# A change to a kernel

A Trainium2 kernel in raw Bass. Each change is traced through the code before it is run; then its result is given, and at the end why.

## The inputs

From the reference program:

~~~python
D_MODEL = 1024
BATCH = 1
SEQ = 1024
DEPTH = 2
GRID_W = 64
CTX_LEN = 256
N_MIXERS = 3
N_MOD = 6
EPS = 1e-6
F32 = jnp.float32
GLA_HEADS = 4
GLA_DK = D_MODEL // 2
GLA_DV = D_MODEL
GLA_HK = GLA_DK // GLA_HEADS
GLA_HV = GLA_DV // GLA_HEADS
GLA_GATE_RANK = 16
GLA_TAU = 16.0
GLA_CHUNK = 64
GLA_IN = 2 * GLA_DK + 2 * GLA_DV
MLA_HEADS = 8
MLA_NOPE = 128
MLA_ROPE = 64
MLA_QK = MLA_NOPE + MLA_ROPE
MLA_V = 128
MLA_Q_RANK = 256
MLA_KV_RANK = 128
MLA_IN = MLA_Q_RANK + MLA_KV_RANK + MLA_ROPE
MLA_QBLOCK = 128
ROPE_THETA = 10000.0
SSM_INNER = 2 * D_MODEL
SSM_HEADDIM = 64
SSM_HEADS = SSM_INNER // SSM_HEADDIM
SSM_STATE = 128
SSM_GROUPS = 4
SSM_CONV = 3
SSM_CHUNK = 64
SSM_BC = SSM_GROUPS * SSM_STATE
SSM_XBC = SSM_INNER + 2 * SSM_BC
SSM_IN = SSM_INNER + SSM_XBC + 2 * SSM_HEADS
FFN_HIDDEN = 2816
FFN_CONV = 3
N_GLA = len(range(0, DEPTH, N_MIXERS))
N_MLA = len(range(1, DEPTH, N_MIXERS))
N_SSM = len(range(2, DEPTH, N_MIXERS))
~~~

The reference program's inputs, by name, type and shape:

~~~text
x: float32 [1, 1024, 1024]
c: float32 [1, 1024]
ctx: float32 [1, 256, 1024]
c_ctx: float32 [1024]
ada_w: float32 [2, 1024, 6144]
ada_b: float32 [2, 6144]
norm_mix_w: float32 [2, 1024]
norm_ffn_w: float32 [2, 1024]
ffn_w_up: float32 [2, 1024, 5632]
ffn_conv_w: float32 [2, 3, 5632]
ffn_conv_b: float32 [2, 5632]
ffn_w_down: float32 [2, 2816, 1024]
gla_w_in: float32 [1, 1024, 3072]
gla_w_g1: float32 [1, 2, 1024, 16]
gla_w_g2: float32 [1, 2, 16, 512]
gla_b_g: float32 [1, 2, 512]
gla_norm_w: float32 [1, 256]
gla_w_out: float32 [1, 1024, 1024]
mla_w_in: float32 [1, 1024, 448]
mla_q_a_norm: float32 [1, 256]
mla_w_uq: float32 [1, 256, 1536]
mla_kv_a_norm: float32 [1, 128]
mla_w_ukv: float32 [1, 128, 2048]
mla_q_norm: float32 [1, 192]
mla_k_norm: float32 [1, 192]
mla_w_out: float32 [1, 1024, 1024]
ssm_w_in: float32 [0, 1024, 5184]
ssm_conv_w: float32 [0, 3, 3072]
ssm_conv_b: float32 [0, 3072]
ssm_dt_bias: float32 [0, 2, 32]
ssm_a_log: float32 [0, 2, 32]
ssm_d: float32 [0, 32]
ssm_norm_w: float32 [0, 2048]
ssm_w_out: float32 [0, 2048, 1024]
~~~

## The kernel

This version passes the check below. Parts that the changes do not touch are left out, as marked.

~~~python
import itertools
from contextlib import ExitStack, contextmanager
import numpy as np
import concourse.bass as bass
from concourse import mybir
F32 = mybir.dt.float32
F32R = mybir.dt.float32r
ACT = mybir.ActivationFunctionType
ALU = mybir.AluOpType
AX = mybir.AxisListType
P = 128
D = 1024
KD = D // P
CTX, SEQ = 256, 1024
T = CTX + SEQ
NT = T // P
EPS = 1e-6
BANK = 512
# ... lines 19 to 21 left out
TAU = 16.0
# ... lines 23 to 27 left out
PICKS = 1 + LEVELS - COARSE + 1
PARTS = (0, 3, 5, NKEY)
KPARTS = len(PARTS) - 1
MH, NOPE, ROPE = 8, 128, 64
QK_W = NOPE + ROPE
Q_RANK = 256
FH = 2816
FT = FH // P
ALL = ((0, 256), (256, 512), (768, 512))
# ... lines 37 to 42 stand in the diff
    return ((w_hi, x_hi), (w_hi, x_lo), (w_lo, x_hi))
class Chip:
    def __init__(self, nc, ctx):
        self.nc, self.ctx, self.n = nc, ctx, 0
        self.stage_sems = []
        self.ps = ctx.enter_context(nc.psum_tensor("ps", [P, 8, BANK], F32))
        self.psf = self.ps[:, :, :].rearrange("p b n -> p (b n)")
        self.total = self.at("squares_total", 218, [P, T])
    def at(self, name, kb, shape, dt=F32):
# ... lines 52 to 64 left out
    def sems(self, *names):
        return [self.sem(n) for n in names]
class Modulation:
    FIRST, REST0 = 16, 32
    def __init__(self, c, adaw_d):
        self.c, self.adaw_d = c, adaw_d
        c.mod = c.at("mod", 17, [P, 96, 2])
# ... lines 72 to 77 left out
        self.bias = c.at("adab", 99, [P, 96])
    def dot(self, dve, w, n, j, junk):
        return dve.tensor_tensor_reduce(junk, w, self.cond[:, j, :], 1.0, self.bias[:, n:n + 1],
                                        ALU.mult, ALU.add, self.c.mod[:, n, j:j + 1])
    def first(self, block, x, x_d, cond_d, adab_d, normw_d, ones_d):
# ... lines 83 to 85 left out
        bias_in, cond_in, consts_in, cond_set, mod_set, eps_set = c.sems(
# ... lines 87 to 90 left out
        def _(sp):
            sp.dma_start(self.cond[:, :, :], cond_d.broadcast_to([P, 2, D])).then_inc(cond_in, 16)
            sp.dma_start(self.bias[:, :], adab_d).then_inc(bias_in, 16)
# ... lines 94 to 145 left out
def normalise(c, block, layer, which, x, h_hi, h_lo, kb, first, seqs, total=None, x_in=None, consts_in=None,
# ... lines 147 to 156 left out
    gain_set, squared, added, summed, logged, rstd_set, scaled, hi_set, low_first, lo_set = c.sems(
# ... lines 158 to 167 left out
    def _(act):
        act.preload_act_table_set("natural_log_exp_and_others")
        for k in range(KD if summing else 0):
            if k >= 2:
                act.wait_ge(added, k - 1)
# ... lines 173 to 177 left out
        else:
            act.wait_ge(added, KD)
            act.wait_ge(eps_set, 3)
        act.activation(total[:, span], c.psf[:, pad:pad + n], ACT.Ln, scale=1.0 / D,
                       bias=c.eps[:, :]).then_inc(logged, 1)
        act.wait_ge(logged, 1)
        if first < CTX:
            act.activation(rstd[:, first:CTX], total[:, first:CTX], ACT.Exp, scale=-0.5).then_inc(rstd_set, 1)
        act.activation(latent_rstd, total[:, CTX:T], ACT.Exp, scale=-0.5).then_inc(rstd_set, 1)
        act.wait_ge(gain_set, 1)
        for k in range(KD):
            for q, (a, b, j) in enumerate(seqs):
                act.wait_ge(scaled, ns * k + q + 1)
                act.activation(h_hi[:, k, a:b], wide[:, k % 3, a:b], ACT.Identity,
                               bias=c.mod[:, base + k, j:j + 1]).then_inc(hi_set, 1)
    @block.vector
    def _(dve):
        nj = len(seqs)
        dve.scalar_tensor_tensor(gain[:, :, 0:nj], c.mod[:, base + 8:base + 16, 0:nj], 1.0,
                                 c.normw[:, 2 * layer + which, :].unsqueeze(2).broadcast_to([P, KD, nj]),
                                 ALU.add, ALU.mult).then_inc(gain_set, 1)
        for k in range(KD if summing and x_in is None else 0):
            dve.wait_ge(squared, k + 1)
            if k == 0:
                dve.tensor_copy(total[:, span], wide[:, 0, span]).then_inc(added, 1)
            else:
                dve.wait_ge(added, k)
                dve.tensor_tensor(total[:, span], total[:, span], wide[:, k % 2, span],
                                  ALU.add).then_inc(added, 1)
        def scale(k):
            if k >= 3:
                dve.wait_ge(lo_set, k - 2)
# ... lines 210 to 214 left out
        dve.wait_ge(rstd_set, 2 if first < CTX else 1)
        dve.wait_ge(gain_set, 1)
        scale(0)
        for k in range(KD):
            if k + 1 < KD:
                scale(k + 1)
            for q, (a, b, j) in enumerate(seqs):
# ... lines 222 to 224 left out
                low.then_inc(lo_set if q == ns - 1 else low_first, 1)
    @block.tensor
    def _(pe):
        if x_in is not None:
            pe.wait_ge(consts_in, 48)
            for k in range(KD):
# ... lines 231 to 234 left out
                mm.then_inc(added, 1)
            return
        if summing:
            pe.wait_ge(added, KD)
# ... lines 239 to 246 left out
def place_weights(c, block, w_d, kb, kt, freed):
    raw, w_hi, w_lo = weight_tiles(c, kb, kt)
    w_in, hi_set, split = c.sems("placed_in", "placed_hi_set", "placed_split")
# ... lines 250 to 254 left out
    def _(pool):
        pool.wait_ge(w_in, 16)
        for s in range(2):
# ... lines 258 to 260 left out
            pool.tensor_tensor(w_lo[:, s, :, :], raw[:, s, :, :], w_hi[:, s, :, :].bitcast(F32),
                               ALU.subtract).then_inc(split, 1)
    return raw, w_hi, w_lo
def project(c, block, w_d, tiles, kt, x_hi, x_lo, groups, kb, evacuate, on="scalar", beside=None,
# ... lines 265 to 267 left out
    hi_set, split, done, read, squared, summed = c.sems(
# ... lines 269 to 291 left out
    def _(pool):
        pool.sem_inc(split, 2 + 2 * have)
        with pool.Fori(have, tiles // 2, 1) as i:
            for s in range(2):
# ... lines 296 to 301 left out
                pool.tensor_tensor(w_lo[:, s, :, :], raw[:, s, :, :],
                                   w_hi[:, s, :, :].bitcast(F32), ALU.subtract).then_inc(split, 1)
    @block.tensor
    def _(pe):
# ... lines 306 to 320 left out
        if tokens is not None:
            turn, finished, value = tokens
# ... lines 323 to 332 left out
            for g, (t, m) in enumerate(groups):
                tiles_next = groups[g + 1][1] // P if g + 1 < len(groups) else 0
                for n in range(tiles_next):
                    turn(pe, (t + m) // P + n)
                    if n == 0:
                        pe.wait_ge(finished, value + (t + m) // P * 2)
                    share(g, work[n * len(work) // tiles_next:(n + 1) * len(work) // tiles_next])
                if not tiles_next:
                    pe.wait_ge(finished, value + (t + m) // P * 2)
# ... lines 342 to 368 left out
    def _(eng):
# ... lines 370 to 379 left out
        else:
            _, sq, total = squares
            def add(m, slot):
                eng.wait_ge(squared, m + 1)
                eng.wait_ge(summed, m + 2)
                eng.tensor_tensor(total[:, span], total[:, span], sq[:, slot, span], ALU.add
                                  ).then_inc(summed, 1)
# ... lines 387 to 400 left out
def gla_low_rank(c, block, wg1_d, h_hi, h_lo, g1, kb, psum_read):
# ... lines 402 to 405 left out
    w_in, hi_set, split, done, ones_set, read = c.sems("wg1_in", "wg1_hi_set", "wg1_split", "g1_done",
# ... lines 407 to 411 left out
    def _(pool):
# ... lines 413 to 416 left out
        pool.tensor_tensor(w_lo[:, :, :], raw[:, :, :], w_hi[:, :, :].bitcast(F32),
                           ALU.subtract).then_inc(split, 1)
# ... lines 419 to 430 left out
    def _(act):
        act.wait_ge(done, 1)
        act.wait_ge(ones_set, 1)
        for q in (0, 32):
            act.activation(g1[q:q + RANK, :], c.psf[q:q + RANK, pad:pad + T], ACT.Copy).then_inc(read, 1)
def first_value_weights(c, block, wvr_d, w_read, ring_read):
# ... lines 437 to 440 left out
    w_in, hi_set, split = c.sems("wvr0_in", "wvr0_hi_set", "wvr0_split")
# ... lines 442 to 446 left out
    def _(pool):
# ... lines 448 to 451 left out
        pool.tensor_tensor(w_lo[:, 0, :, :], raw[:, 0, :, :], w_hi[:, 0, :, :].bitcast(F32),
                           ALU.subtract).then_inc(split, 1)
# ... lines 454 to 465 left out
def gla_values(c, wvr_d, vr_d, h_hi, h_lo, modulate, weights, gates, g1, w2_d, tree_d):
# ... lines 467 to 470 left out
    hi_set, split, done, read, small, tree_set = c.sems("wvr_hi_set", "wvr_split", "vr_done", "vr_read", "w2_in",
# ... lines 472 to 474 left out
    g1_copied, gate_done, gate_read, neg_set, exp_set, log_set, lg_set, lgh_set, lg_split = c.sems(
# ... lines 476 to 481 left out
    with c.stage() as block:
# ... lines 483 to 497 left out
        def _(pool):
            pool.sem_inc(split, 3)
            for m in range(1, tiles):
# ... lines 501 to 507 left out
                pool.tensor_tensor(w_lo[:, s, :, :], raw[:, s, :, :],
                                   w_hi[:, s, :, :].bitcast(F32), ALU.subtract).then_inc(split, 1)
# ... lines 510 to 591 left out
        def _(dve):
            for d in range(2):
# ... lines 594 to 602 left out
                dve.tensor_tensor(gates.lg_lo[:, d, :], gates.lg[:, :], gates.lg_hi[:, d, :].bitcast(F32),
                                  ALU.subtract).then_inc(lg_split, 1)
def gla_scan(c, qk, v, o, g1, gates, mask_d, w2_d, vr_d):
# ... lines 606 to 617 left out
    (w2_in, mask_in, v_first, v_rest, g1_copied, gate_done, abs_set, exp_set, log_set, lg_set, lgh_set, lg_split,
     e_done, e_set, q_set, fade_set, k_set, tree_done, turned, kt_set, cleared, picked, o_done, o_added,
     ks_done, s_set) = c.sems(
# ... lines 621 to 646 left out
    with c.stage() as block:
        @block.sync
        def _(sp):
            sp.dma_start(mask[:, :, :], mask_d).then_inc(mask_in, 16)
            for at, sem in ((slice(0, 2), v_first), (slice(2, NT), v_rest)):
# ... lines 652 to 668 left out
        def _(pe):
# ... lines 670 to 673 left out
            def gate(s, d):
# ... lines 675 to 764 left out
        def _(act):
# ... lines 766 to 772 left out
            def keep_output(s, u, chunk):
                d, h = divmod(u, GH)
                act.wait_ge(o_done, s * U + (u + 3))
                act.activation(o[:, bass.ds(chunk[d], 1), h * GDV:(h + 1) * GDV],
                               c.psf[:, O_PS:O_PS + GDV].unsqueeze(1), ACT.Copy).then_inc(o_added, 1)
# ... lines 778 to 787 left out
            def gate_log(s, d):
                act.wait_ge(abs_set, s * 2 + (d + 1))
                act.activation(decayed_log[:, :], decayed_log[:, :], ACT.Exp, scale=-1.0).then_inc(exp_set, 1)
                act.wait_ge(exp_set, s * 2 + (d + 1))
                act.activation(decayed_log[:, :], decayed_log[:, :], ACT.Ln, bias=1.0).then_inc(log_set, 1)
            def gate_high(s, d):
# ... lines 794 to 796 left out
                act.activation(lg_hi[:, d, :], gate_ps, ACT.Copy).then_inc(lgh_set, 1)
            def decay(s, u):
# ... lines 799 to 803 left out
                act.activation(e[:, u % 2, :], c.psf[:, E_PS:E_PS + NBLK * P], ACT.Exp,
                               scale=1.0 / TAU).then_inc(e_set, 1)
# ... lines 806 to 839 left out
        def _(dve):
# ... lines 841 to 850 left out
            def gate_low(s, d):
                dve.wait_ge(lgh_set, s * 2 + (d + 1))
                dve.tensor_tensor(lg_lo[:, d, :], gate_ps, lg_hi[:, d, :].bitcast(F32),
                                  ALU.subtract).then_inc(lg_split, 1)
# ... lines 855 to 914 left out
def gla_finish(c, block, o, y_hi, y_lo, gnorm_d, vr_d):
# ... lines 916 to 922 left out
    small, squared, logged, rs_set, normed, gated, turned, hi_set, lo_set = c.sems(
# ... lines 924 to 939 left out
    def _(act):
        act.preload_act_table_set("natural_log_exp_and_others")
        act.sem_inc(squared, GH)
        def sums(i, s):
            t = i * 2 + s
            act.wait_ge(gated, t + 1)
# ... lines 946 to 955 left out
            act.activation(rs[:, s, :], rs[:, s, :], ACT.Exp, scale=-0.5).then_inc(rs_set, 1)
        def high(i, s):
            t = i * 2 + s
            for half in range(2):
                act.wait_ge(turned, t * 2 + (half + 5))
                act.activation(y_hi[:, 4 * half:4 * half + 4, bass.ds(t * P, P)],
                               c.ps[:, 6 + half, :].rearrange("p (k t) -> p k t", t=P),
                               ACT.Copy).then_inc(hi_set, 1)
        tiles(act, sums, high)
    @block.vector
    def _(dve):
        dve.sem_inc(gated, 2)
        dve.sem_inc(lo_set, 2)
        dve.sem_inc(normed, 2 * GH)
        dve.wait_ge(small, 16)
        def norm(i, s):
# ... lines 972 to 981 left out
            dve.tensor_tensor(y[:, s, :], y[:, s, :], r[:, s, :], ALU.mult).then_inc(gated, 1)
        def low(i, s):
            t = i * 2 + s
            for half in range(2):
                at = slice(4 * half, 4 * half + 4)
                dve.wait_ge(hi_set, t * 2 + (half + 1))
                dve.tensor_tensor(y_lo[:, at, bass.ds(t * P, P)],
                                  c.ps[:, 6 + half, :].rearrange("p (k t) -> p k t", t=P),
                                  y_hi[:, at, bass.ds(t * P, P)].bitcast(F32), ALU.subtract
                                  ).then_inc(lo_set, 1)
        tiles(dve, norm, low)
    def turn(pe, t):
        if t == 0:
            pe.sem_inc(turned, 4)
        pe.wait_ge(gated, t + 3)
        for half in range(2):
            pe.wait_ge(lo_set, t * 2 + (half + 1))
# ... lines 999 to 1003 left out
def ffn(c, block, layer, h_hi, h_lo, resid, groups, seqs, wup_d, conv_d, wdn_d, out_d, ready):
# ... lines 1005 to 1009 left out
    ND = KD * G
    act_hi = c.at("act_hi", 101, [P, 2, T], F32R)
    act_lo = c.at("act_lo", 111, [P, 2, T], F32R)
    y = c.at("conv", 121, [P, 2, T])
    up_raw = c.at("up_raw", 131, [P, 2, KD, P])
    cw = c.at("conv_w", 139, [P, FT * 2 * 4])
# ... lines 1016 to 1018 left out
    dn_hi = c.at("dn_hi", 201, [P, 2, D], F32R)
    dn_lo = c.at("dn_lo", 209, [P, 2, D], F32R)
    (small, dn_in, up_hi_set, up_split, dn_hi_set, dn_split, up_done, u_read, dn_done, added, centred, tap,
     silu_set, mult_set, hi_set, lo_set, tap0) = c.sems(
# ... lines 1023 to 1026 left out
    gate = layer * 48 + 5 * KD
# ... lines 1028 to 1031 left out
    place = [room[j * len(room) // ND] for j in range(ND)]
    in_gate = sum(p < per_half for p in place)
    def u(half):
        return c.psf[:, 3 * half * BANK + pad:3 * half * BANK + pad + n]
    def tiles(eng, body):
        body(eng, 0, 0, False)
        body(eng, 1, 1, True)
        with eng.Fori(1, FT // 2, 1) as i:
# ... lines 1040 to 1042 left out
    def _(sp):
        sp.dma_start(cw[:, :], conv_d).then_inc(small, 16)
        with sp.Fori(0, FT, 1) as f:
# ... lines 1046 to 1050 left out
        if out_d is not None:
            for m in range(KD):
                sp.wait_ge(added, (FT - 1) * ND + G * (m + 1) + 2)
                sp.dma_start(out_d[:, m, :], resid[:, m, CTX:T]).then_inc(stored, 16)
            sp.wait_ge(stored, 16 * KD)
    @block.gpsimd
    def _(pool):
        pool.sem_inc(up_split, 2)
        pool.sem_inc(dn_split, 1)
        with pool.Fori(0, FT // 2, 1) as i:
            for s in range(2):
                f = i * 2 + s
                for half in range(2):
# ... lines 1064 to 1069 left out
                    pool.tensor_tensor(up_lo[:, half, :, :], up_raw[:, half, :, :],
                                       up_hi[:, half, :, :].bitcast(F32), ALU.subtract
                                       ).then_inc(up_split, 1)
                pool.wait_ge(dn_in, (i * 2 + s + 1) * 16)
                pool.wait_ge(dn_done, (i * 2 + s + 1) * ND)
                pool.nop(nofuse=True)
                pool.tensor_scalar(dn_hi[:, s, :], dn_raw[:, :], 1.0, 1.0, ALU.mult, ALU.mult
                                   ).then_inc(dn_hi_set, 1)
                pool.wait_ge(dn_hi_set, i * 2 + s + 1)
                pool.tensor_tensor(dn_lo[:, s, :], dn_raw[:, :], dn_hi[:, s, :].bitcast(F32),
                                   ALU.subtract).then_inc(dn_split, 1)
    @block.tensor
# ... lines 1082 to 1092 stand in the diff
        def up(half, k, at, t, w):
            for a, b in split_passes(up_hi, up_lo, h_hi, h_lo):
                mm = pe.matmul(c.psf[:, at:at + w], a[:, half, k, :], b[:, k, t:t + w],
                               start=(k == 0 and a is up_hi and b is h_hi),
                               stop=(k == KD - 1 and a is up_lo))
            return mm
        def first_tile():
            pe.wait_ge(up_split, 4)
            for k in range(KD):
# ... lines 1102 to 1107 left out
        def body(pe, f, s, with_down):
# ... lines 1109 to 1111 left out
            for half in range(2):
                pe.wait_ge(up_split, f * 2 + (half + 3))
                pe.wait_ge(u_read, f * 2 + (half + 1))
                at = 3 * half * BANK + pad
                for t, w in groups:
                    for k in range(KD):
# ... lines 1118 to 1120 left out
                        while j < ND and place[j] == step:
                            if j == 0:
                                pe.wait_ge(lo_set, f + 1)
                                pe.wait_ge(dn_split, f + 1)
                            down(f - 1, 1 - s, j)
                            j += 1
                        step += 1
                    at += w
        tiles(pe, body)
# ... lines 1130 to 1136 stand in the diff
        def centre(f, half):
            act.wait_ge(up_done, f * 2 + (half + 3))
            act.activation(y[:, half, span], u(half), ACT.Identity,
                           scale=cw[:, bass.ds(f * 8 + (half * 4 + 1), 1)],
                           bias=cw[:, bass.ds(f * 8 + (half * 4 + 3), 1)]).then_inc(centred, 1)
        with act.Fori(0, FT // 2, 1) as i:
            for s in range(2):
                f = i * 2 + s
                act.wait_ge(lo_set, f + 1)
                centre(f, 0)
                act.wait_ge(u_read, f * 2 + 3)
                act.activation(y[:, 0, span], y[:, 0, span], ACT.Silu).then_inc(silu_set, 1)
                centre(f, 1)
                act.wait_ge(mult_set, f + 1)
                act.wait_ge(dn_done, (f + 1) * ND)
                act.activation(act_hi[:, s, span], y[:, 0, span], ACT.Copy).then_inc(hi_set, 1)
    @block.vector
    def _(dve):
        dve.sem_inc(u_read, 2)
        dve.sem_inc(added, 2)
        dve.sem_inc(lo_set, 1)
        dve.wait_ge(small, 16)
        C = 2 * len(seqs)
        def convolve(f, half):
            dve.wait_ge(centred, f * 2 + (half + 1))
            taps = 0
            for a, b, _ in seqs:
                dve.scalar_tensor_tensor(
                    y[:, half, a + 1:b], u(half)[:, a - first:b - 1 - first],
                    cw[:, bass.ds(f * 8 + half * 4, 1)], y[:, half, a + 1:b], ALU.mult, ALU.add
                ).then_inc(tap, 1)
            for q, (a, b, _) in enumerate(seqs):
                dve.wait_ge(tap, f * (2 * len(seqs)) + (half * len(seqs) + q + 1))
                mm = dve.scalar_tensor_tensor(
                    y[:, half, a:b - 1], u(half)[:, a + 1 - first:b - first],
                    cw[:, bass.ds(f * 8 + (half * 4 + 2), 1)], y[:, half, a:b - 1], ALU.mult, ALU.add)
                if q == len(seqs) - 1:
# ... lines 1174 to 1186 stand in the diff
            if with_down:
                for j in range(in_gate):
                    add(f - 1, j)
            dve.wait_ge(lo_set, f + 1)
            convolve(f, 0)
            if with_down:
                for j in range(in_gate, ND):
                    add(f - 1, j)
            convolve(f, 1)
            dve.wait_ge(silu_set, f + 1)
            dve.wait_ge(u_read, f * 2 + 4)
            if len(seqs) > 1:
                dve.wait_ge(tap0, f * 2 + 2)
            dve.tensor_tensor(y[:, 0, span], y[:, 0, span], y[:, 1, span], ALU.mult).then_inc(mult_set, 1)
            dve.wait_ge(hi_set, f + 1)
            dve.tensor_tensor(act_lo[:, s, span], y[:, 0, span], act_hi[:, s, span].bitcast(F32),
# ... lines 1203 to 1212 stand in the diff
    base = layer * 48 + 24
    gate = layer * 48 + 5 * KD
    ND = KD * 2
    x_hi = c.at("x7_hi", 21, [P, 7, HK, HALF], F32R)
    x_lo = c.at("x7_lo", 77, [P, 7, HK, HALF], F32R)
    w11, w22 = c.at("w11", 125, [P, HK, HALF]), c.at("w22", 69, [P, HK, HALF])
    e2, w12 = c.at("e2", 133, [P, HK, HALF]), c.at("w12", 181, [P, HK, HALF])
    rstd, w21 = c.at("rstd", 201, [P, SEQ]), c.at("w21", 205, [P, HK, HALF])
    act_hi, act_lo = c.at("act_hi", 133, [P, SEQ], F32R), c.at("act_lo", 137, [P, SEQ], F32R)
    y = c.at("conv", 181, [P, 2, SEQ])
# ... lines 1223 to 1225 left out
    dn_hi, dn_lo = c.at("dn_hi", 205, [P, D], F32R), c.at("dn_lo", 209, [P, D], F32R)
    ua, ub = c.at("u_a", 213, [P, HALF]), c.at("u_b", 215, [P, HALF])
    cw = c.at("conv_w", 217, [P, FT * 2 * 4])
    gain = c.at("gain", 20.75, [P, KD, 1])
    shift = c.at("shift_step", 217.75, [P, HK, 1])
    slots = list(holes) + [(c.at("w7_hi", 218, [P, HK, P], F32R)[:, :, :],
                            c.at("w7_lo", 220, [P, HK, P], F32R)[:, :, :])]
    (small, gain_set, summed, logged, rstd_set, scaled, differed, x_hi_set, x_split) = c.sems(
        "small", "gain_set", "summed", "logged", "rstd_set", "scaled", "differed", "x_hi_set", "x_split")
    (sums, w_hi_set, w_split, dn_in, dn_hi_set, dn_split, product_done, p1_set, mixed, centred, tap, u_read,
     silu_set, mult_set, hi_set, lo_set, dn_done, added, stored, edge) = c.sems(
# ... lines 1237 to 1242 stand in the diff
        return c.ps[:, SEVEN_BANKS[n], :]
# ... lines 1244 to 1249 stand in the diff
            for s in range(SLOTS):
                body(eng, i * SLOTS + (s + 1), s + 1, True)
    @block.sync
    def _(sp):
        for h in range(2):
            sp.dma_start(raw[:, h, :, :], wup_d[h]).then_inc(up_in[h], 16)
        sp.dma_start(cw[:, :], conv_d).then_inc(small, 16)
        sp.wait_ge(rstd_set, 1)
        sp.dma_start(dn_raw[:, :], wdn_d[0]).then_inc(dn_in, 16)
        with sp.Fori(1, FT, 1) as f:
            sp.wait_ge(sums, f * 4)
            sp.dma_start(raw[:, 0, :, :], wup_d[f * 2]).then_inc(up_in[0], 16)
            sp.wait_ge(w_split, f * 7)
            sp.dma_start(raw[:, 1, :, :], wup_d[f * 2 + 1]).then_inc(up_in[1], 16)
            sp.wait_ge(dn_split, f)
# ... lines 1265 to 1271 stand in the diff
    def _(pool):
        a11, a12 = raw[:, 0, 0:HK, :], raw[:, 0, HK:KD, :]
        a21, a22 = raw[:, 1, 0:HK, :], raw[:, 1, HK:KD, :]
        def split(f, s, n, source):
            w_hi, w_lo = slots[(s + n) % SLOTS]
            pool.wait_ge(product_done, f * 7 + (n + 1))
            pool.nop(nofuse=True)
            pool.tensor_scalar(w_hi, source, 1.0, 1.0, ALU.mult, ALU.mult).then_inc(w_hi_set, 1)
            pool.wait_ge(w_hi_set, f * 7 + (n + 1))
            pool.tensor_tensor(w_lo, source, w_hi.bitcast(F32), ALU.subtract).then_inc(w_split, 1)
        def body(pool, f, s, with_down):
# ... lines 1283 to 1287 left out
            pool.tensor_tensor(s1[:, :, :], a21, a22, ALU.add).then_inc(sums, 1)
            pool.wait_ge(sums, f * 4 + 1)
            pool.tensor_tensor(s2[:, :, :], s1[:, :, :], a11, ALU.subtract).then_inc(sums, 1)
# ... lines 1291 to 1294 left out
            if with_down:
                pool.wait_ge(dn_in, f * 16)
                pool.wait_ge(dn_done, f * ND + (1 - ND))
                pool.wait_ge(x_split, 7 * HK)
                pool.nop(nofuse=True)
                pool.tensor_scalar(dn_hi[:, :], dn_raw[:, :], 1.0, 1.0, ALU.mult, ALU.mult).then_inc(dn_hi_set, 1)
                pool.wait_ge(dn_hi_set, f)
                pool.tensor_tensor(dn_lo[:, :], dn_raw[:, :], dn_hi[:, :].bitcast(F32), ALU.subtract
                                   ).then_inc(dn_split, 1)
            split(f, s, 3, s1[:, :, :])
            pool.tensor_tensor(a21, a11, a21, ALU.subtract).then_inc(sums, 1)
            pool.wait_ge(w_split, f * 7 + 3)
            pool.tensor_tensor(s2[:, :, :], a12, s2[:, :, :], ALU.subtract).then_inc(sums, 1)
# ... lines 1308 to 1312 left out
        pool.wait_ge(dn_in, FT * 16)
        pool.wait_ge(dn_done, (FT - 1) * ND + 1)
        pool.tensor_scalar(dn_hi[:, :], dn_raw[:, :], 1.0, 1.0, ALU.mult, ALU.mult).then_inc(dn_hi_set, 1)
        pool.wait_ge(dn_hi_set, FT)
        pool.tensor_tensor(dn_lo[:, :], dn_raw[:, :], dn_hi[:, :].bitcast(F32), ALU.subtract
                           ).then_inc(dn_split, 1)
    @block.tensor
    def _(pe):
        for h in range(2):
            mm = pe.matmul(c.ps[:, h, :], c.ones[:, :], c.total[:, CTX + h * HALF:CTX + (h + 1) * HALF],
                           start=True, stop=True)
        mm.then_inc(summed, 1)
        pe.sem_inc(product_done, SLOTS)
        pe.sem_inc(dn_done, 1)
        def down(f, j):
            m, t = j // 2, j % 2 * HALF
            pe.wait_ge(added, f * ND + (j + 1))
            for a, b in split_passes(dn_hi, dn_lo, act_hi, act_lo):
                mm = pe.matmul(c.ps[:, 6 + j % 2, :], a[:, m * P:(m + 1) * P], b[:, t:t + HALF],
                               start=(a is dn_hi and b is act_hi), stop=(a is dn_lo))
            mm.then_inc(dn_done, 1)
        def body(pe, f, s, with_down):
            j = 0
            for n in range(7):
                w_hi, w_lo = slots[(s + n) % SLOTS]
# ... lines 1338 to 1340 left out
                if with_down and n == 0:
                    pe.wait_ge(mixed, f * 7 - 2)
                if with_down and n == 1:
                    pe.wait_ge(u_read, f * 2 - 1)
                if with_down and n == 3:
                    pe.wait_ge(u_read, f * 2)
                for k in range(HK):
                    if not with_down:
                        pe.wait_ge(x_split, n * HK + k + 1)
                    for a, b in split_passes(w_hi, w_lo, x_hi, x_lo):
                        mm = pe.matmul(bank(n), a[:, k, :], b[:, n, k, :], start=(k == 0 and a is w_hi and b is x_hi),
                                       stop=(k == HK - 1 and a is w_lo))
                    if k == HK - 1:
                        mm.then_inc(product_done, 1)
                    while with_down and j < ND and place[j] == n * HK + k:
                        if j == 0:
                            pe.wait_ge(lo_set, f)
                            pe.wait_ge(dn_split, f)
# ... lines 1359 to 1368 stand in the diff
        act.wait_ge(summed, 1)
        act.activation(rstd[:, :], u(0), ACT.Ln, scale=1.0 / D, bias=c.eps[:, :]).then_inc(logged, 1)
        act.wait_ge(logged, 1)
        act.activation(late, rstd[:, :], ACT.Exp, scale=-0.5).then_inc(rstd_set, 1)
        act.wait_ge(gain_set, 2)
        for k in range(KD):
            act.wait_ge(scaled, k + 1)
            act.activation(x_hi[:, k // HK, k % HK, :], (w11 if k < HK else w21)[:, k % HK, :], ACT.Identity,
                           bias=c.mod[:, base + k, 0:1]).then_inc(x_hi_set, 1)
        for k in range(HK):
            act.wait_ge(differed, 2 + k // 2)
            act.activation(x_hi[:, 2, k, :], e2[:, k, :], ACT.Identity, bias=c.mod[:, base + HK + k, 0:1]
                           ).then_inc(x_hi_set, 1)
        act.wait_ge(product_done, 1 + SLOTS)
        act.activation(ua[:, :], bank(0), ACT.Copy).then_inc(p1_set, 1)
        for k in range(HK):
            act.activation(x_hi[:, 3, k, :], w11[:, k, :], ACT.Copy).then_inc(x_hi_set, 1)
        for k in range(HK):
            act.activation(x_hi[:, 4, k, :], w22[:, k, :], ACT.Identity, bias=c.mod[:, base + HK + k, 0:1]
                           ).then_inc(x_hi_set, 1)
        act.wait_ge(differed, 4)
        for k in range(HK):
            act.activation(x_hi[:, 5, k, :], w12[:, k, :], ACT.Identity, bias=shift[:, k, 0:1]
                           ).then_inc(x_hi_set, 1)
        act.wait_ge(differed, 5)
        for k in range(HK):
            act.wait_ge(x_split, 4 * HK + k + 1)
            act.activation(x_hi[:, 6, k, :], w21[:, k, :], ACT.Copy).then_inc(x_hi_set, 1)
        act.wait_ge(small, 16)
        def centre(f, half):
            act.activation(y[:, half, :], u(half), ACT.Identity,
                           scale=cw[:, bass.ds(f * 8 + (half * 4 + 1), 1)],
                           bias=cw[:, bass.ds(f * 8 + (half * 4 + 3), 1)]).then_inc(centred, 1)
        def value(f):
            act.wait_ge(mixed, f * 7 + 7)
            centre(f, 1)
        def rounded(f, after_downs):
            act.wait_ge(mult_set, f + 1)
            if after_downs:
                act.wait_ge(dn_done, f * ND + 1)
            act.activation(act_hi[:, :], late, ACT.Copy).then_inc(hi_set, 1)
        def body(act, f, s, with_down):
            if with_down:
                value(f - 1)
                act.wait_ge(product_done, f * 7 + (1 + SLOTS))
                act.activation(ua[:, :], bank(0), ACT.Copy).then_inc(p1_set, 1)
                rounded(f - 1, True)
            act.wait_ge(mixed, f * 7 + 4)
            centre(f, 0)
# ... lines 1418 to 1425 stand in the diff
                                 c.normw[:, 2 * layer + 1, :].unsqueeze(2), ALU.add, ALU.mult).then_inc(gain_set, 1)
        dve.tensor_tensor(shift[:, :, :], c.mod[:, base + HK:base + KD, 0:1], c.mod[:, base:base + HK, 0:1],
                          ALU.subtract).then_inc(gain_set, 1)
        dve.sem_inc(added, 2)
        def scale(k, half):
            into = ((w11, w12) if k < HK else (w21, w22))[half]
            dve.scalar_tensor_tensor(into[:, k % HK, :], resid[:, k, CTX + half * HALF:CTX + (half + 1) * HALF],
                                     gain[:, k, 0:1], late[:, half * HALF:(half + 1) * HALF], ALU.mult, ALU.mult
                                     ).then_inc(scaled, 1)
        def low(n, k, source, bias):
            dve.wait_ge(x_hi_set, n * HK + k + 1)
            dve.scalar_tensor_tensor(x_lo[:, n, k, :], source[:, k, :], bias, x_hi[:, n, k, :].bitcast(F32),
                                     ALU.add, ALU.subtract).then_inc(x_split, 1)
        def low_plain(n, k, source):
            dve.wait_ge(x_hi_set, n * HK + k + 1)
            dve.tensor_tensor(x_lo[:, n, k, :], source[:, k, :], x_hi[:, n, k, :].bitcast(F32), ALU.subtract
                              ).then_inc(x_split, 1)
        def first_sum(f):
            dve.wait_ge(p1_set, f + 1)
            dve.wait_ge(product_done, f * 7 + (2 + SLOTS))
            dve.tensor_tensor(bank(1), bank(1), ua[:, :], ALU.add).then_inc(mixed, 1)
        def second_sum(f):
            dve.wait_ge(product_done, f * 7 + (3 + SLOTS))
            dve.wait_ge(mixed, f * 7 + 1)
            dve.tensor_tensor(ua[:, :], bank(2), ua[:, :], ALU.add).then_inc(mixed, 1)
        def third_sum(f):
            dve.wait_ge(product_done, f * 7 + (4 + SLOTS))
            dve.wait_ge(mixed, f * 7 + 2)
            dve.tensor_tensor(ub[:, :], bank(3), ua[:, :], ALU.add).then_inc(mixed, 1)
        def gate_sum(f):
            dve.wait_ge(product_done, f * 7 + (5 + SLOTS))
            dve.wait_ge(mixed, f * 7 + 3)
            dve.tensor_tensor(bank(4), bank(4), ub[:, :], ALU.add).then_inc(mixed, 1)
        def value_sums(f):
            dve.wait_ge(product_done, f * 7 + (6 + SLOTS))
            dve.tensor_tensor(ua[:, :], bank(5), ua[:, :], ALU.add).then_inc(mixed, 1)
            dve.wait_ge(mixed, f * 7 + 5)
            dve.tensor_tensor(bank(3), bank(3), ua[:, :], ALU.add).then_inc(mixed, 1)
        dve.wait_ge(gain_set, 2)
        dve.wait_ge(rstd_set, 1)
        scale(0, 0)
        for k in range(KD):
            if k + 1 < KD:
                scale(k + 1, 0)
            else:
                scale(0, 1)
            low(k // HK, k % HK, w11 if k < HK else w21, c.mod[:, base + k, 0:1])
        for k in range(1, KD):
            scale(k, 1)
        dve.wait_ge(scaled, 2 * KD)
        dve.wait_ge(x_split, HK)
        dve.tensor_tensor(w11[:, :, :], w12[:, :, :], w11[:, :, :], ALU.subtract).then_inc(differed, 1)
# ... lines 1478 to 1486 left out
        dve.tensor_tensor(w12[:, :, :], w22[:, :, :], w12[:, :, :], ALU.subtract).then_inc(differed, 1)
# ... lines 1488 to 1492 left out
        dve.tensor_tensor(w21[:, :, :], e2[:, :, :], w21[:, :, :], ALU.subtract).then_inc(differed, 1)
# ... lines 1494 to 1500 left out
        def add(f, j):
            m, t = j // 2, CTX + j % 2 * HALF
            dve.wait_ge(dn_done, f * ND + (j + 2))
            dve.scalar_tensor_tensor(
                resid[:, m, t:t + HALF], c.ps[:, 6 + j % 2, :], c.mod[:, gate + m, 0:1],
                resid[:, m, t:t + HALF], ALU.mult, ALU.add).then_inc(added, 1)
        def taps(f, half):
            dve.wait_ge(centred, f * 2 + (half + 1))
            dve.scalar_tensor_tensor(
                y[:, half, 1:SEQ], u(half)[:, 0:SEQ - 1], cw[:, bass.ds(f * 8 + half * 4, 1)],
                y[:, half, 1:SEQ], ALU.mult, ALU.add).then_inc(tap, 1)
            dve.wait_ge(tap, f * 2 + (half + 1))
            to = late if half else y[:, 0, :]
            dve.scalar_tensor_tensor(
                to[:, 0:SEQ - 1], u(half)[:, 1:SEQ], cw[:, bass.ds(f * 8 + (half * 4 + 2), 1)],
                y[:, half, 0:SEQ - 1], ALU.mult, ALU.add).then_inc(u_read, 1)
        def value(f, between):
            dve.wait_ge(product_done, f * 7 + (7 + SLOTS))
            dve.tensor_tensor(bank(6), ua[:, :], bank(6), ALU.subtract).then_inc(mixed, 1)
            dve.wait_ge(added, f * ND + 2)
            taps(f, 1)
            dve.tensor_copy(late[:, SEQ - 1:SEQ], y[:, 1, SEQ - 1:SEQ]).then_inc(edge, 1)
            dve.wait_ge(silu_set, f + 1)
            dve.wait_ge(u_read, f * 2 + 2)
            dve.wait_ge(edge, f + 1)
            dve.tensor_tensor(late, y[:, 0, :], late, ALU.mult).then_inc(mult_set, 1)
            if between:
                first_sum(f + 1)
            dve.wait_ge(hi_set, f + 1)
            dve.tensor_tensor(act_lo[:, :], late, act_hi[:, :].bitcast(F32), ALU.subtract).then_inc(lo_set, 1)
        def body(dve, f, s, with_down):
            j = 0
            def adds(step):
                nonlocal j
                while j < ND and place[j] < step:
                    add(f - 1, j)
# ... lines 1537 to 1541 left out
            value(f - 1, True)
            second_sum(f)
            adds(16)
            third_sum(f)
            adds(19)
            gate_sum(f)
            adds(20)
            taps(f, 0)
            adds(26)
# ... lines 1551 to 1559 stand in the diff
        @block.sync
        def _(sp):
            for dst, src in pairs:
                sp.dma_start(dst, src).then_inc(done, 16)
            sp.wait_ge(done, 16 * len(pairs))
def gla_layer(c, a, x0):
    h_hi = c.at("h0_hi", 101, [P, KD, T], F32R)
    h_lo = c.at("h0_lo", 141, [P, KD, T], F32R)
    qk = c.at("qk", 21, [P, 2 * GH, T])
    g1 = c.at("g1", 213, [64, T])
    def keep(act, m, ps):
        return act.activation(qk[:, bass.ds(m, 1), :], ps.unsqueeze(1), ACT.Copy,
                              scale=c.q_scale[:, bass.ds(m, 1)])
# ... lines 1573 to 1589 left out
    resid = c.at("resid", 141, [P, KD, T])
    with c.stage() as block:
        tokens = gla_finish(c, block, o, y_hi, y_lo, a["gnorm"], a["vr"])
        add_projection(c, block, a["wgo"], y_hi, y_lo, resid, ALL, BOTH_SEQ, 0, 181, (resid[:, :, :], a["xT"]),
                       c.total, tokens=tokens)
    return resid
def add_projection(c, block, w_d, y_hi, y_lo, resid, groups, seqs, layer, kb, load, total, ready=None,
                   tokens=None, placed=None):
    first = groups[0][0]
    added = c.sem("resid_added")
    sq = c.at("resid_sq", kb + 3 * KD, [P, 2, T])
    def evacuate(dve, m, ps):
        for a, b, j in seqs:
            r = resid[:, bass.ds(m, 1), a:b]
            last = dve.scalar_tensor_tensor(
                r, ps[:, a - first:b - first].unsqueeze(1),
                c.mod[:, bass.ds(m + (layer * 48 + 2 * KD), 1), j:j + 1], r, ALU.mult, ALU.add)
            if b < T:
                last.then_inc(added, 1)
        return last
    project(c, block, w_d, KD, KD, y_hi, y_lo, groups, kb, evacuate, on="vector", beside=load,
            squares=(resid, sq, total), ready=ready, tokens=tokens, placed=placed)
def ffn_layer(c, a, layer, resid, first, out_d=None):
# ... lines 1613 to 1627 left out
    fold, half = c.at("fold", 212, [P, P]), c.at("half", 212.5, [P, P])
# ... lines 1629 to 1638 left out
def mla_latents(c, block, raw, cq_hi, cq_lo, ckv, ckv_hi, ckv_lo, k_pe, pe_sq, consts):
# ... lines 1640 to 1645 left out
    qa, kva, norms, half, fold, rope = consts
    squared, summed, logged, rstd_set, full_set, hi_set, lo_set, rotated, folded, copied = c.sems(
# ... lines 1648 to 1652 left out
    def _(act):
        for j in range(4):
            act.activation(sq[:, j, :], raw[:, j, :], ACT.Square).then_inc(squared, 1)
        for n, (at, width) in enumerate(((A, Q_RANK), (B, P))):
            act.wait_ge(summed, n + 1)
            act.activation(total[:, n, :], c.psf[:, at:at + T], ACT.Ln, scale=1.0 / width,
                           bias=c.eps[:, :]).then_inc(logged, 1)
        for n in range(2):
            act.wait_ge(logged, n + 1)
            act.activation(rstd[:, n, :], total[:, n, :], ACT.Exp, scale=-0.5).then_inc(rstd_set, 1)
        act.wait_ge(summed, 3)
        act.activation(pe_sq[:, :], c.psf[:, A:A + T], ACT.Copy).then_inc(copied, 1)
        act.wait_ge(folded, 1)
        act.activation(k_pe[:, :], c.psf[:, B:B + T], ACT.Copy).then_inc(copied, 1)
# ... lines 1667 to 1685 left out
    def _(dve):
# ... lines 1687 to 1695 left out
        for j in range(2):
            dve.wait_ge(hi_set, j + 1)
            dve.tensor_tensor(cq_lo[:, j, :], full[:, j, lat], cq_hi[:, j, :].bitcast(F32),
                              ALU.subtract).then_inc(lo_set, 1)
        dve.wait_ge(hi_set, 3)
        dve.tensor_tensor(ckv_lo[:, :], ckv[:, :], ckv_hi[:, :].bitcast(F32), ALU.subtract
                          ).then_inc(lo_set, 1)
# ... lines 1703 to 1718 left out
def attention(c, block, a, cq_hi, cq_lo, ckv, ckv_hi, ckv_lo, k_pe, pe_sq, rope, norms, o2, latents):
# ... lines 1720 to 1746 left out
    MAX, NEG, SUM, INV, LOG, QR = range(6)
    k_weight = c.at("k_weight", 20.25, [P, 1])
    q_eps = c.at("q_eps", 19.4375, [P, 1])
    (wv_in, wk_in, wq_in, w_hi_set, w_split, consts_set, piece_done, act_read, dve_read, k_sq_set, k_logged,
     k_rstd_set, k_normed, kp_set, k_hi_set, k_lo_set, q_sq_set, q_added, q_hi_set, q_pe_hi_set, fold_in, k_lo_zero,
     q_rstd_set, v_hi_set) = c.sems(
# ... lines 1753 to 1755 left out
    (s_done, max_set, neg_set, p_set, inv_set, normed, turned, pth_set, ptl_set, pv_done, o_set) = c.sems(
# ... lines 1757 to 1801 left out
    def _(pool):
        def prepare(h, step, part, slot):
            if step == "w":
# ... lines 1805 to 1817 left out
                pool.tensor_tensor(wq_lo[:, :, :], wq[:, :, :], wq_hi[:, :, :].bitcast(F32),
                                   ALU.subtract).then_inc(w_split, 1)
# ... lines 1820 to 1843 left out
            elif step == "q_pe":
                pool.wait_ge(q_sq_set, h * 4 + SQUARES["q_pe", part])
                squares = q_sq[part]
                pool.tensor_tensor(squares[0:ROPE, 0, :], squares[0:ROPE, 0, :], squares[0:ROPE, 1, :],
                                   ALU.add).then_inc(q_added, 1)
# ... lines 1849 to 1984 left out
    def _(act):
        act.preload_act_table_set("natural_log_exp_and_others")
        act.sem_inc(o_set, 1)
        def prepare(h, step, part):
# ... lines 1989 to 1991 left out
            if step == "k":
# ... lines 1993 to 1998 left out
                act.activation(kf[:, t:t + m], work[:, 0:m], ACT.Copy).then_inc(act_read, 1)
            elif step == "k_log":
# ... lines 2001 to 2005 left out
                act.activation(rstd[:, t:t + m], rstd[:, t:t + m], ACT.Exp, scale=-0.5).then_inc(k_rstd_set, 1)
            elif step == "q":
# ... lines 2008 to 2011 left out
                act.activation(q_hi[:, 0, half], work, ACT.Copy).then_inc(q_hi_set, 1)
            elif step == "q_pe":
                act.activation(q_sq[part][:, 1, :], work, ACT.Square).then_inc(q_sq_set, 1)
            elif step == "q_fold":
                act.activation(q_hi[:, 1, half], work, ACT.Copy).then_inc(q_pe_hi_set, 1)
# ... lines 2017 to 2023 left out
        def exponential(h, t):
# ... lines 2025 to 2027 left out
            act.activation(p[:, t % 2, :], c.psf[:, S_PS[t % 2]:S_PS[t % 2] + T], ACT.Exp,
                           scale=stats[:, QR, t:t + 1], bias=stats[:, NEG, t:t + 1],
                           accum_out=stats[:, SUM, t:t + 1]).then_inc(p_set, 1)
        def out(h, pair):
            act.wait_ge(pv_done, h * PAIRS + (pair + 1))
            act.activation(o2[:, bass.ds(h, 1), pair * 2 * P:(pair + 1) * 2 * P],
                           c.psf[:, O_PS:O_PS + 2 * P].unsqueeze(1), ACT.Copy).then_inc(o_set, 1)
# ... lines 2035 to 2197 left out
def split_outputs(c, block, o2, y_hi, y_lo):
    hi_set, lo_set = c.sems("y_hi_set", "y_lo_set")
# ... lines 2200 to 2210 left out
def build(nc, a, out):
    with ExitStack() as ctx:
        c = Chip(nc, ctx)
        x0 = c.at("x0", 21, [P, KD, T])
        resid = gla_layer(c, a, x0)
# ... lines 2216 to 2218 left out
def tree_constants():
# ... lines 2220 to 2222 left out
    for level in range(LEVELS):
        size = P >> level
        edge = t // size * size + size // 2 - 1
# ... lines 2226 to 2268 left out
    half = np.zeros((P, P), np.float32)
# ... lines 2270 to 2322 left out
~~~

## The check

Each version is built for the chip and then run in the instruction-level simulator with its race detector on. The run must end, and the outputs must be finite and agree with the reference within bounds. A version can fail by a data race, a semaphore race, a deadlock, NaN or inf, wrong values, a read of memory that it has not written, or a refusal by the build. The simulator fills memory that was never written with NaN and refuses most reads of bytes that still belong to an earlier tile. The race detector takes semaphore waits and drains, with what follows from them, as order. Queue order serves between TensorE's matmuls and transposes, except in the row-tile case below; on another engine it does not order a compute instruction's write after an earlier compute instruction's read, whatever the distance. It also counts as data races, when nothing orders them, two engines on one PSUM bank and 32-partition quadrant, reads included; two matmuls from different row tiles of one tiling mode into one bank and quadrant; and two Pool instructions in which different Q7 cores both read or both write the same 16 partitions, the cores being counted from each operand's start partition. A wait on an engine's compute instruction covers its earlier compute instructions. Most reads of SBUF or PSUM bytes last written under another tensor's name are refused, padding included.

## Change 1, to the kernel above

~~~diff
--- before.py
+++ after.py
@@ -37,6 +37,7 @@
 LATENT = ((CTX, 512), (CTX + 512, 512))
 BOTH_SEQ = ((0, CTX, 1), (CTX, T, 0))
 LATENT_SEQ = ((CTX, T, 0),)
+LAST_BANKS = (6, 7, 0, 1)
 def lead(groups):
     return BANK - groups[0][1]
 def split_passes(w_hi, w_lo, x_hi, x_lo):
@@ -1082,11 +1083,11 @@
     def _(pe):
         pe.sem_inc(up_done, 2)
         pe.sem_inc(dn_done, 2 * ND)
-        def down(f, s, j):
+        def down(f, s, j, banks=(6, 7)):
             m, (t, w) = j // G, groups[j % G]
-            pe.wait_ge(added, f * ND + (j + 1))
+            pe.wait_ge(added, f * ND + (j + 3 - len(banks)))
             for a, b in split_passes(dn_hi, dn_lo, act_hi, act_lo):
-                mm = pe.matmul(c.ps[:, 6 + j % 2, 0:w], a[:, s, m * P:(m + 1) * P],
+                mm = pe.matmul(c.ps[:, banks[j % len(banks)], 0:w], a[:, s, m * P:(m + 1) * P],
                                b[:, s, t:t + w], start=(a is dn_hi and b is act_hi),
                                stop=(a is dn_lo))
             mm.then_inc(dn_done, 1)
@@ -1130,7 +1131,7 @@
         pe.wait_ge(lo_set, FT + 1)
         pe.wait_ge(dn_split, FT + 1)
         for j in range(ND):
-            down(FT - 1, 1, j)
+            down(FT - 1, 1, j, LAST_BANKS)
     @block.scalar
     def _(act):
         act.wait_ge(small, 16)
@@ -1174,13 +1175,13 @@
                     mm.then_inc(u_read, 1)
                 else:
                     mm.then_inc(tap0, 1)
-        def add(f, j):
+        def add(f, j, banks=(6, 7)):
             m, (t, w) = j // G, groups[j % G]
             if j == 0:
                 dve.wait_ge(added, f * ND + 2)
             dve.wait_ge(dn_done, f * ND + (j + 1 + 2 * ND))
             dve.scalar_tensor_tensor(
-                resid[:, m, t:t + w], c.ps[:, 6 + j % 2, 0:w],
+                resid[:, m, t:t + w], c.ps[:, banks[j % len(banks)], 0:w],
                 c.mod[:, gate + m, cond[t]:cond[t] + 1], resid[:, m, t:t + w], ALU.mult, ALU.add
             ).then_inc(added, 1)
         def body(dve, f, s, with_down):
@@ -1203,10 +1204,11 @@
                               ALU.subtract).then_inc(lo_set, 1)
         tiles(dve, body)
         for j in range(ND):
-            add(FT - 1, j)
+            add(FT - 1, j, LAST_BANKS)
 HALF = SEQ // 2
 HK = KD // 2
 SEVEN_BANKS = (4, 0, 5, 3, 1, 4, 2)
+SEVEN_LAST = (4, 5, 0, 1)
 SLOTS = 3
 def seven_ffn(c, block, layer, resid, wup_d, conv_d, wdn_d, out_d, holes):
     span = slice(CTX, T)
@@ -1237,6 +1239,8 @@
         "sums", "w_hi_set", "w_split", "dn_in", "dn_hi_set", "dn_split", "product_done", "p1_set", "mixed",
         "centred", "tap", "u_read", "silu_set", "mult_set", "act_hi_set", "act_lo_set", "dn_done", "added",
         "stored", "edge")
+    last_centred, last_tap, last_mult, last_hi_set, last_lo_set = c.sems(
+        "last_centred", "last_tap", "last_mult", "last_hi_set", "last_lo_set")
     up_in = [c.sem(f"up_in{h}") for h in range(2)]
     place = (13, 14, 14, 15, 16, 16, 17, 18, 18, 19, 19, 24, 25, 26, 26, 27)
     def bank(n):
@@ -1244,6 +1248,9 @@
     def u(half):
         return c.psf[:, 2 * half * BANK:2 * half * BANK + SEQ]
     late = c.psf[:, 6 * BANK:6 * BANK + SEQ]
+    LAST = (FT - 1) * 8 + 4
+    def part(half):
+        return slice(half * HALF, (half + 1) * HALF)
     def units(eng, body):
         body(eng, 0, 0, False)
         with eng.Fori(0, (FT - 1) // SLOTS, 1) as i:
@@ -1265,7 +1272,7 @@
             sp.dma_start(dn_raw[:, :], wdn_d[f]).then_inc(dn_in, 16)
         if out_d is not None:
             for m in range(KD):
-                sp.wait_ge(added, (FT - 1) * ND + 2 * (m + 1) + 2)
+                sp.wait_ge(added, (FT - 1) * ND + KD + (m + 1) + 2)
                 sp.dma_start(out_d[:, m, :], resid[:, m, span]).then_inc(stored, 16)
             sp.wait_ge(stored, 16 * KD)
     @block.gpsimd
@@ -1359,10 +1366,15 @@
                         down(f - 1, j)
                         j += 1
         units(pe, body)
-        pe.wait_ge(lo_set, FT)
         pe.wait_ge(dn_split, FT)
         for j in range(ND):
-            down(FT - 1, j)
+            m, half = j % KD, j // KD
+            pe.wait_ge(last_lo_set, half + 1)
+            pe.wait_ge(added, (FT - 1) * ND + max(j - 1, 0))
+            for a, b in split_passes(dn_hi, dn_lo, act_hi, act_lo):
+                mm = pe.matmul(c.ps[:, SEVEN_LAST[j % 4], :], a[:, m * P:(m + 1) * P], b[:, part(half)],
+                               start=(a is dn_hi and b is act_hi), stop=(a is dn_lo))
+            mm.then_inc(dn_done, 1)
     @block.scalar
     def _(act):
         act.preload_act_table_set("natural_log_exp_and_others")
@@ -1418,8 +1430,14 @@
             act.wait_ge(u_read, f * 2 + 1)
             act.activation(y[:, 0, :], y[:, 0, :], ACT.Silu).then_inc(silu_set, 1)
         units(act, body)
-        value(FT - 1)
-        rounded(FT - 1, True)
+        act.wait_ge(mixed, FT * 7)
+        for half in range(2):
+            act.activation(y[:, 1, part(half)], u(1)[:, part(half)], ACT.Identity,
+                           scale=cw[:, LAST + 1:LAST + 2], bias=cw[:, LAST + 3:LAST + 4]).then_inc(last_centred, 1)
+        act.wait_ge(dn_done, (FT - 1) * ND + 1)
+        for half in range(2):
+            act.wait_ge(last_mult, half + 1)
+            act.activation(act_hi[:, part(half)], late[:, part(half)], ACT.Copy).then_inc(last_hi_set, 1)
     @block.vector
     def _(dve):
         dve.scalar_tensor_tensor(gain[:, :, :], c.mod[:, base + KD:base + 2 * KD, 0:1], 1.0,
@@ -1551,9 +1569,48 @@
             value_sums(f)
             adds(28)
         units(dve, body)
-        value(FT - 1, False)
-        for j in range(ND):
-            add(FT - 1, j)
+        def first_tap(half):
+            a, b = max(half * HALF, 1), (half + 1) * HALF
+            dve.wait_ge(last_centred, half + 1)
+            dve.scalar_tensor_tensor(y[:, 1, a:b], u(1)[:, a - 1:b - 1], cw[:, LAST:LAST + 1], y[:, 1, a:b],
+                                     ALU.mult, ALU.add).then_inc(last_tap, 1)
+        def second_tap(half):
+            a, b = half * HALF, min((half + 1) * HALF, SEQ - 1)
+            dve.wait_ge(last_tap, half + 1)
+            dve.wait_ge(last_centred, 2)
+            dve.scalar_tensor_tensor(late[:, a:b], u(1)[:, a + 1:b + 1], cw[:, LAST + 2:LAST + 3], y[:, 1, a:b],
+                                     ALU.mult, ALU.add).then_inc(u_read, 1)
+        def gated(half):
+            dve.wait_ge(u_read, 2 * FT + half)
+            dve.tensor_tensor(late[:, part(half)], y[:, 0, part(half)], late[:, part(half)], ALU.mult
+                              ).then_inc(last_mult, 1)
+        def last_low(half):
+            dve.wait_ge(last_hi_set, half + 1)
+            dve.tensor_tensor(act_lo[:, part(half)], late[:, part(half)], act_hi[:, part(half)].bitcast(F32),
+                              ALU.subtract).then_inc(last_lo_set, 1)
+        def last_add(j):
+            m, t = j % KD, CTX + j // KD * HALF
+            dve.wait_ge(dn_done, (FT - 1) * ND + (j + 2))
+            dve.scalar_tensor_tensor(
+                resid[:, m, t:t + HALF], c.ps[:, SEVEN_LAST[j % 4], :], c.mod[:, gate + m, 0:1],
+                resid[:, m, t:t + HALF], ALU.mult, ALU.add).then_inc(added, 1)
+        dve.wait_ge(product_done, (FT - 1) * 7 + (7 + SLOTS))
+        dve.tensor_tensor(bank(6), ua[:, :], bank(6), ALU.subtract).then_inc(mixed, 1)
+        dve.wait_ge(added, (FT - 1) * ND + 2)
+        dve.wait_ge(silu_set, FT)
+        first_tap(0)
+        second_tap(0)
+        gated(0)
+        first_tap(1)
+        last_low(0)
+        second_tap(1)
+        dve.tensor_copy(late[:, SEQ - 1:SEQ], y[:, 1, SEQ - 1:SEQ]).then_inc(edge, 1)
+        dve.wait_ge(edge, FT)
+        gated(1)
+        last_add(0)
+        last_low(1)
+        for j in range(1, ND):
+            last_add(j)
 def load_store(c, pairs):
     done = c.sem("copied")
     with c.stage() as block:
~~~

### Trace

1. Hunks in order.
   - `LAST_BANKS = (6, 7, 0, 1)`: a new constant.
   - `ffn` PE `down`: new `banks` argument, with the `added` wait now `j + 3 - len(banks)`. The last tile's downs use four PSUM banks.
   - `ffn` DVE `add`: same bank choice; the last tile's adds pass `LAST_BANKS`.
   - `SEVEN_LAST = (4, 5, 0, 1)`.
   - `seven_ffn`: five new semaphores, `LAST`, `part`.
   - SP: the output wait becomes `KD + (m + 1) + 2`.
   - PE tail: downs in half-major order, gated on `last_lo_set` and `added`.
   - ACT tail: centring and rounding by halves of `y[:, 1]`, `late`, `act_hi`.
   - DVE tail: taps, gating, low parts and adds by halves.

2. `ffn`, counts. `dve.sem_inc(added, 2)` makes add number i (counted over all tiles) bring `added` to i + 3. With two banks, down j waits for j + 1, which is add j-2: the old rule. With four banks it waits for j - 1, which is add j-4, the previous user of that bank. For j = 4 (bank 6) the value is f·ND + 3, so add 0 is done. For j = ND-1 it is f·ND + ND - 2, so add ND-5 is done. The default argument gives `j + 3 - 2 = j + 1`, unchanged.

3. Does the start of the last tile still protect banks 6 and 7? For j = 0 the wait is only f·ND - 1, while the last add of tile FT-2 on bank 6 (j = ND-2, ND being 24 or 16) brings `added` to f·ND + 1. That wait alone is too weak. However, `pe.wait_ge(lo_set, FT + 1)` stands before the loop. `lo_set` starts at 1, so FT + 1 is reached by the `act_lo` instruction of tile FT-1, and DVE issues all `add(f - 1, j)` before it in the same body. A wait on an engine's compute instruction covers its earlier compute instructions, so banks 6 and 7 are free.

4. Banks 0 and 1 in `ffn`. `u(half)` starts at `3 * half * BANK + pad`. With ALL, pad is 256 and n is 1280, so u(0) fills banks 0 to 2 and u(1) 3 to 5. With LATENT, pad is 0 and u(0) is banks 0 and 1. The last readers of u(0) are ACT `centre(FT-1, 0)` and DVE `convolve(FT-1, 0)`. DVE waits on `centred` before convolving, and both precede the `lo_set` increment. Each w is at most 512, so a down fits one bank. DVE reads bank `banks[j % 4]` after its down, at dn_done `f*ND + j + 1 + 2*ND`, while PE is at most on the three other banks. The add order is unchanged, so the SP wait there still fits.

5. `seven_ffn`, bank map. `SEVEN_BANKS = (4, 0, 5, 3, 1, 4, 2)`; u(0) is banks 0 and 1, u(1) is 2 and 3, `late` is 6 and 7. FT = 22, and `units` runs f = 0, then 7 × 3 more, so f = 21 is its last. DVE's body there performs `value(20, True)`, all adds of tile 20 (largest place 27, `adds(28)`), `taps(21, 0)` and `value_sums(21)`. Left for the tail is the value half of tile 21.

6. Semaphore values entering the tail. `mixed` is 21·7 + 6 = 153; the bank(6) subtraction makes 154 = `FT * 7`, which ACT awaits. `u_read` is 2·21 + 1 = 43. `edge` is 21. `added` is 21·16 + 2 = 338, the value `(FT - 1) * ND + 2`. `silu_set` reaches 22 through ACT's last body, which needs only `u_read` 43, already supplied by `taps(21, 0)`.

7. ACT centring. It writes y[:, 1, 0:512] from bank 2 and 512:1024 from bank 3. Could DVE still be reading tile 20's y[:, 1]? Those reads precede the instruction that brings `mixed` to 154, so they are covered. `LAST = 21*8 + 4` matches `f * 8 + half * 4` for half 1; LAST + 3 = 175 is the last column of `FT * 8 = 176`.

8. DVE taps against ACT.
   - `first_tap(0)` waits `last_centred` 1 and reads u(1)[0:511], bank 2 only, while ACT may be on bank 3: different banks.
   - `second_tap(0)` reads u(1)[1:513], which enters bank 3, but waits `last_centred` 2, so ACT has finished.
   - `first_tap(1)` covers 512:1024 and reads u(1)[511:1023], waiting for 2.
   - `second_tap(1)` covers 512:1023, and the copy supplies column 1023 after `last_tap` 2.
   - Column 0 gets no left tap because of `max(..., 1)`. `second_tap` stores to `late`, so the neighbouring u values stay intact.

9. Gating and rounding. `second_tap(0)` makes `u_read` 44 = 2·FT, exactly what `gated(0)` awaits; `second_tap(1)` makes 45 for `gated(1)`. `edge` becomes 22 = FT. Each gate increments `last_mult`; ACT then reads bank 6 or bank 7. While ACT reads bank 6, DVE runs `first_tap(1)` on banks 2 and 3. `last_low(0)` waits `last_hi_set` 1, after ACT has left bank 6. While ACT reads bank 7, DVE does `last_add(0)` on bank 4. No shared bank results. Each DVE instruction has one PSUM tensor input, within the limit of the Trainium skill's PSUM page.

10. Reuse of `late`, `act_hi`, `act_lo`. Writing `late` follows the wait for `added` 338, so tile 20's downs in banks 6 and 7 are read out. ACT waits `dn_done` 337 before `act_hi`: PE's initial 1 plus 336 downs. PE had waited `lo_set` for tile 20, so DVE's read of the old `act_hi` is ordered too. `act_lo` follows DVE's own waits on those downs.

11. PE tail. j = 0..7 need `last_lo_set` 1, j = 8..15 need 2. j = 0..3 use banks 4, 5, 0, 1 with `added` at 336, 336, 337, 338, already met; their last readers (value_sums, second_sum, `taps(21, 0)`, ACT centre) precede `last_low(0)` in DVE order or through DVE waits. j = 4 waits 339, which is add 0; j = 15 waits 350, which is add 11. The downs read `act_hi`/`act_lo` half 0 while ACT and DVE write half 1: disjoint bytes. `dn_split` FT = 22 is 21 loop splits plus Pool's final one.

12. Deadlock? PE reaches j = 4, needing `last_add(0)`, which needs only down 0 (`dn_done` 338). `last_add(0)` precedes `last_low(1)`, and that waits only on ACT. j = 8 needs `last_lo_set` 2 and `added` 343, add 4; add 4 needs down 4. No cycle closes.

13. Output. Add KD + m brings `added` to 336 + 8 + m + 3, the SP wait's value exactly; half 0 of that m was added earlier. The removed waits on `lo_set` FT go with removed increments; the printed lines await no tile-21 value of `hi_set`, `lo_set`, `mult_set` or `centred`. Five more semaphores are small beside the 256 on the core, of which some are reserved; the full live count cannot be formed, as `stage` is left out.

14. Weighing. The riskiest new access is the first last-tile down in `ffn`, whose `added` wait is too weak by itself; `pe.wait_ge(lo_set, FT + 1)` closes it. Next is `second_tap(0)` crossing into bank 3, closed by `dve.wait_ge(last_centred, 2)`. No fault remains in the printed lines, so the forecast is a pass.

Verdict before the run: it passes the check (chance of passing: 92 in 100).

### Result

The version passed the check. It also gave the right result on a Trainium2 chip.

## Why change 1 passed

A near version failed with a data race:

~~~text
PsumBankConflict: PSUM bank conflict (core 0): DVE READ(ps) and the earlier Activation READ(ps) both use PSUM bank 3, partitions 0-31, and nothing orders them: the earlier instruction is Activation instruction #1487 and engine DVE is only synchronized with Activation instructions through #1486.
Prior Instruction I-19982 : ACT Activation out=[dt.float32@conv_406_18483_set+1536:[[2048, 128], [1, 512]]] in=[dt.float32@ps_set+1536:[[4096, 128], [1, 512]], dt.float32@conv_w_415_18492_set+175:[[176, 128], [1, 1]], dt.float32@conv_w_415_18492_set+173:[[176, 128], [1, 1]], 0] func=ActivationFunctionType.Identity  update:S[last_centred_449]++1
[cut]
~~~

From that version to this one:

~~~diff
--- before.py
+++ after.py
@@ -1578,4 +1578,5 @@
             a, b = half * HALF, min((half + 1) * HALF, SEQ - 1)
             dve.wait_ge(last_tap, half + 1)
+            dve.wait_ge(last_centred, 2)
             dve.scalar_tensor_tensor(late[:, a:b], u(1)[:, a + 1:b + 1], cw[:, LAST + 2:LAST + 3], y[:, 1, a:b],
                                      ALU.mult, ALU.add).then_inc(u_read, 1)
~~~

The weakest place is DVE's `second_tap(0)`. It reads `u(1)[:, a + 1:b + 1]`, which is u(1)[1:513]. Since u(1) starts at bank 2, column 512 lies in bank 3, where ACT's second centring reads `u(1)[:, part(1)]`. `first_tap(0)` has waited only for `last_centred` 1, and `last_tap` says nothing about ACT. The line `dve.wait_ge(last_centred, 2)` keeps it right. `first_tap(1)` reads u(1)[511:1023] and waits for 2 itself.

The near version lacks exactly that line. Its message names the ACT read `ps_set+1536` (bank 3, 512 columns) with weights at +173 and +175, which are LAST + 1 and LAST + 3, LAST being 172. That is the half-1 centring. DVE was ordered only through #1486, likely the half-0 centring, and the DVE instruction is `second_tap(0)`, since the one line that differs stands in `second_tap` and `first_tap(1)` waits for 2 itself; the printed part of the message does not name it.

The rule comes from the check's statement and the message: two engines on one bank and quadrant need an order, reads included. The Trainium skill's PSUM page says the same, with `PSUM_COLLISION` measured for ScalarE read against VectorE read. The near version on a chip is not run.

The four-bank downs hold separately: from j = 4 on, each `added` wait names the add four places back, and `lo_set` or `last_lo_set` guards the first use.

The trace in hindsight. The forecast was right. Step 8 decided it: it saw u(1)[1:513] enter bank 3 and closed it with `last_centred` 2, the line the near version lacks. Step 14 ranked the `ffn` down above it; no run tests that ranking.

Step 13 is false in "the printed lines await no tile-21 value of" ... `centred`: `taps(21, 0)` waits for 21·2 + 1 = 43, supplied by `centre(21, 0)`; the value half's 44 is what vanished. Step 6 is false in "ACT's last body, which needs only `u_read` 43": that body also waits, for instance, for `mixed` 21·7 + 4 = 151. Step 9 is false in "Each DVE instruction has one PSUM tensor input": the `tensor_copy` into `late[:, SEQ - 1:SEQ]` has none, which is still within the limit. None of these changes the result.

The pass settles the open semaphore count of step 13 for the build.

To carry over. When a stage is cut into halves aligned to PSUM banks, check each shifted read, such as a convolution tap, for the column that crosses into the next bank, and see that it waits for the other engine's work on that bank too.
